# A change to a kernel

A Trainium2 kernel in Tile. Each change is traced through the code before it is run; then its result is given, and at the end why.

## The inputs

From the reference program:

~~~python
D_MODEL = 1024
BATCH = 1
SEQ = 512
DEPTH = 1
DEC_BATCH = 8
DEC_SEQ = 1
PAST_LEN = 4096
PAGE_SIZE = 128
POOL_WINDOWS = (2, 4, 8, 16)
N_POOL_GROUPS = len(POOL_WINDOWS)
POOL_GROUP_DIM = D_MODEL // 8
POOL_DIM = N_POOL_GROUPS * POOL_GROUP_DIM
POOL_STATE = max(POOL_WINDOWS) - 1
SSD_HEAD_DIM = 64
SSD_HEADS = D_MODEL // SSD_HEAD_DIM
SSD_DIM = SSD_HEADS * SSD_HEAD_DIM
SSD_GROUPS = 2
SSD_STATE = 128
SSD_CONV = 4
SSD_CHUNK = 128
CONV_DIM = SSD_DIM + 2 * SSD_GROUPS * SSD_STATE
MIX_DIM = POOL_DIM + SSD_DIM
IN_DIM = POOL_DIM + SSD_DIM + CONV_DIM + SSD_HEADS
FFN_DIM = 2816
EPS = 1e-6
kernel_name = "hymba_pool_ssd_macaron_step"
_drawn_inputs = setup_inputs
def setup_inputs(seed: int = 0) -> dict:
    key = jax.random.key(seed)
    ks = jax.random.split(key, 24)
    f32 = jnp.float32
    nrm = lambda k, shape, s: jax.random.normal(k, shape, f32) * s
    gain = lambda k, shape: 1.0 + 0.05 * jax.random.normal(k, shape, f32)
    dt0 = jnp.exp(jax.random.uniform(ks[13], (DEPTH, SSD_HEADS), f32,
                                     np.log(1e-3).astype(np.float32), np.log(1e-1).astype(np.float32)))
    return {
        "x_prompt": nrm(ks[0], (BATCH, SEQ, D_MODEL), 1.0),
        "x_sample": nrm(ks[1], (DEC_BATCH, DEC_SEQ, D_MODEL), 1.0),
        "state_pool": nrm(ks[2], (DEPTH, DEC_BATCH, POOL_STATE, POOL_DIM), 1.0),
        "state_conv": nrm(ks[3], (DEPTH, DEC_BATCH, SSD_CONV - 1, CONV_DIM), 1.0),
        "state_ssm": nrm(ks[4], (DEPTH, DEC_BATCH, SSD_HEADS, SSD_HEAD_DIM, SSD_STATE), 0.1),
        "ffn1_norm": gain(ks[5], (DEPTH, D_MODEL)),
        "ffn1_w_gate": nrm(ks[6], (DEPTH, D_MODEL, FFN_DIM), D_MODEL ** -0.5),
        "ffn1_w_up": nrm(ks[7], (DEPTH, D_MODEL, FFN_DIM), D_MODEL ** -0.5),
        "ffn1_w_down": nrm(ks[8], (DEPTH, FFN_DIM, D_MODEL), FFN_DIM ** -0.5),
        "mix_norm": gain(ks[9], (DEPTH, D_MODEL)),
        "w_in": nrm(ks[10], (DEPTH, D_MODEL, IN_DIM), D_MODEL ** -0.5),
        "w_pool": nrm(ks[11], (DEPTH, N_POOL_GROUPS, POOL_GROUP_DIM, POOL_GROUP_DIM), POOL_GROUP_DIM ** -0.5),
        "pool_scale": gain(ks[12], (DEPTH, POOL_DIM)),
        "conv_w": nrm(ks[14], (DEPTH, SSD_CONV, CONV_DIM), SSD_CONV ** -0.5),
        "conv_b": nrm(ks[15], (DEPTH, CONV_DIM), 0.01),
        "dt_bias": dt0 + jnp.log(-jnp.expm1(-dt0)),
        "a_log": jnp.log(jax.random.uniform(ks[16], (DEPTH, SSD_HEADS), f32, 1.0, 16.0)),
        "d_skip": gain(ks[17], (DEPTH, SSD_HEADS)),
        "ssd_norm": gain(ks[18], (DEPTH, SSD_DIM)),
        "w_out": nrm(ks[19], (DEPTH, MIX_DIM, D_MODEL), MIX_DIM ** -0.5),
        "ffn2_norm": gain(ks[20], (DEPTH, D_MODEL)),
        "ffn2_w_gate": nrm(ks[21], (DEPTH, D_MODEL, FFN_DIM), D_MODEL ** -0.5),
        "ffn2_w_up": nrm(ks[22], (DEPTH, D_MODEL, FFN_DIM), D_MODEL ** -0.5),
        "ffn2_w_down": nrm(ks[23], (DEPTH, FFN_DIM, D_MODEL), FFN_DIM ** -0.5),
        "final_norm": gain(jax.random.fold_in(key, 99), (D_MODEL,)),
    }
def setup_inputs(seed=0):
    import zlib
    import numpy as np
    out = dict(_drawn_inputs(seed))
    spreads = {}
    factors = {'pool_scale': 3.169, 'conv_b': 3.067, 'd_skip': 2.942, 'ffn2_norm': 3.977}
    for name, (base, spread) in spreads.items():
        noise = np.random.default_rng([zlib.crc32(name.encode()), seed]).standard_normal(out[name].shape)
        drawn = base * np.exp(spread * noise) if base else spread * noise
        out[name] = __import__('jax').numpy.asarray(drawn.astype(out[name].dtype))
    for name, factor in factors.items():
        out[name] = (out[name] * factor).astype(out[name].dtype)
    return out
~~~

## The kernel

This version passes the check below. Parts that the changes do not touch are left out, as marked.

~~~python
from collections import namedtuple
from contextlib import ExitStack, nullcontext
import numpy as np
import concourse.bass as bass
import concourse.tile as tile
from concourse import mybir
from concourse._compat import with_exitstack
F32 = mybir.dt.float32
F32R = mybir.dt.float32r
AF = mybir.ActivationFunctionType
ALU = mybir.AluOpType
PSUM = bass.MemoryType.PSUM
DRAM = bass.MemoryType.DRAM
P = 128
D = 1024
SEQ = 512
NS = 8
NT = SEQ + NS
HB = NT // 2
HALVES = (slice(0, HB), slice(HB, NT))
KD = D // P
# ... lines 22 to 29 left out
NX = 8
# ... lines 31 to 36 left out
TQ = HB // 4
QUARTERS = slice(0, HB // 2), slice(HB // 2, HB)
# ... lines 39 to 55 left out
for _n, _w in (("ffn1_norm", KD), ("mix_norm", KD), ("ffn2_norm", KD), ("final_norm", KD), ("pool_scale", 4),
# ... lines 57 to 61 left out
def tile_trunk_step(ctx: ExitStack, tc: tile.TileContext, ins: dict, outs: dict):
# ... lines 63 to 67 left out
    wp = ctx.enter_context(tc.tile_pool(name="wp", bufs=3, side="right"))
    tmp = ctx.enter_context(tc.tile_pool(name="tmp", bufs=2, side="right"))
# ... lines 70 to 73 left out
    vx = act.tile([P, NVEC + KD * NT], F32, tag="h", name="h")
    vec = vx[:, :NVEC]
    h = vx[:, NVEC:].rearrange("p (d t) -> p d t", d=KD)
# ... lines 77 to 82 left out
    def queued(*ins):
        stack = ExitStack()
        for i in ins:
            stack.enter_context(tc.issue_after(i))
        return stack
    raws = wp.tile([P, 2, 2, 1024], F32, tag="raw", bufs=1, name="raw")
    turns = []
    def raw_pair(name):
        if name != "2_2":
            turns.append(name)
        return raws[:, len(turns) % 2]
    half, ends, added = [], [], []
    def raw_tile(name):
# ... lines 96 to 98 left out
        return half.pop()
# ... lines 100 to 102 left out
    def weight_homes(n, name, hp, nb, tags):
        if hp is wp:
            popped = len(homes) > 1
            hp, nb, tags = homes.pop(0) if popped else homes[0]
            if third and not popped:
                third.append(name)
# ... lines 109 to 111 left out
    def split(src, n, name, hp, nb, tags, then=()):
        hi, lo = weight_homes(n, name, hp, nb, tags)
        h, l = hi, lo
        if len(src.shape) == 3:
            h, l = (t.rearrange("p (j c) -> p j c", j=src.shape[1]) for t in (hi, lo))
        cast = nc.scalar.copy(h, src)
        with queued(*then):
            low = nc.vector.tensor_tensor(out=l, in0=src, in1=h.bitcast(F32), op=ALU.subtract)
        ends[:] = cast.ins, low.ins
        return hi, lo
    def split_sums(src, nk, name, hp):
        if nk == 4:
            return split(src, 1024, name, hp, 2, ("shi", "slo"))
        parts = weight_homes(2 * nk * P, name, hp, 2, ("shi", "slo"))
        h, l = (t.rearrange("p (q j c) -> p q j c", q=2, j=nk) for t in parts)
        ends[:] = part(h, l, src)
        return parts
    def load_unit(src, n, name, then=()):
        raw = raw_tile(name)[:, :n]
        nc.sync.dma_start(out=raw, in_=src)
        return split(raw, n, name, wp, 3, ("whi", "wlo"), then)
    def mm3(ps, whi, wlo, xhi, xlo, start, stop, pin=False, **kw):
        first = nc.tensor.matmul(ps, whi, xhi, start=start, stop=False, **kw)
        if pin:
            tc.keep_in_program_order(first)
        nc.tensor.matmul(ps, whi, xlo, start=False, stop=False, **kw)
        nc.tensor.matmul(ps, wlo, xhi, start=False, stop=stop, **kw)
    def mm_low_last(ps, whi, wlo, xhi, xlo, start, pin=False, **kw):
        for k, w in enumerate(whi):
            for x in (xhi[k], xlo[k]):
                mm = nc.tensor.matmul(ps, w, x, start=start, stop=False, **kw)
                if pin:
                    tc.keep_in_program_order(mm)
                start = pin = False
        for k, w in enumerate(wlo):
            nc.tensor.matmul(ps, w, xhi[k], start=False, stop=k == len(wlo) - 1, **kw)
    def ws(w, k, m=P):
        return w[:, k * m : (k + 1) * m]
    def stat(name):
        return (act.tile([P, NT], F32, tag="acc", name=f"acc_{name}"),
                act.tile([P, NT], F32, tag="r", name=f"r_{name}"))
    def new_x(xp, name):
# ... lines 154 to 166 stand in the diff
            nc.scalar.activation(out=acc[:, hs], in_=h[:, d, hs], func=AF.Square)
# ... lines 168 to 176 stand in the diff
            nc.scalar.activation(out=nx[2], in_=h[:, d], func=AF.Square)
            return
        sq = home
        if home is None:
            sq = wx.tile([P, 2, HB], F32, tag="ac", bufs=3, name=f"sq_{name}_{d}").rearrange("p b t -> p (b t)")
        square = nc.scalar.activation(out=sq, in_=h[:, d], func=AF.Square)
        add = nc.vector.tensor_tensor(out=nx[2], in0=nx[2], in1=sq, op=ALU.add)
        return square.ins, add.ins
    def rstd(r, acc, hs, width, name, pin=False):
        ps = bank(f"psr_{name}")[:, : hs.stop - hs.start]
        for k, sq in enumerate(acc):
            mm = nc.tensor.matmul(ps, ones, sq, start=k == 0, stop=k == len(acc) - 1)
            if pin:
                tc.keep_in_program_order(mm)
        root = nc.scalar.activation(out=r[:, hs], in_=ps, func=AF.Sqrt, bias=eps, scale=1.0 / width)
        recip = nc.vector.reciprocal(out=r[:, hs], in_=r[:, hs])
        return root.ins, recip.ins
    def rstds(nx, name, pin=False):
        for b, hs in enumerate(HALVES):
            ends = rstd(nx[3], [nx[2][:, hs]], hs, D, f"{name}{b}", pin)
        return ends
    def new_xt(xp, name):
        return (xp.tile([P, KD // 2, 7, HB], F32R, tag="xth", name=f"xth_{name}"),
                xp.tile([P, KD // 2, 7, HB], F32R, tag="xtl", name=f"xtl_{name}"), *stat(name))
    def scaled(cell, norm, j, name, halves=False):
        xg = cell(f"xg_{name}{j}")
        for d, out in ((j, xg[:, 0::3]), (j + KD // 2, xg[:, 1:3])):
            hd = h[:, d].rearrange("p (b t) -> p b t", b=2)
            for s in (slice(0, 1), slice(1, 2)) if halves else (slice(0, 2),):
                nc.scalar.activation(out=out[:, s], in_=hd[:, s], func=AF.Copy, scale=v(norm, d))
# ... lines 207 to 214 left out
    def part_by_dma(hi, lo, s, home):
        nc.scalar.copy(hi, s)
        nc.scalar.activation(out=lo, in_=hi.bitcast(F32), func=AF.Copy, scale=-1.0)
        nc.gpsimd.dma_start(out=lo, in_=home, accum_op=ALU.add)
# ... lines 219 to 222 left out
    def prep_pair(nx, cell, xg, j, name, late=None):
        xth, xtl, _, _ = nx
# ... lines 225 to 228 left out
        parts(xg[:, 0:3], slice(0, 3))
        if late is not None:
            late.append(lambda: parts(xd, slice(3, 7)))
            return None
        return last.ins, *parts(xd, slice(3, 7))
    Down = namedtuple("Down", "c d")
    class Ffn:
        def __init__(self, nx, i, wx, gp, direct):
            self.nx, self.i, self.wx, self.gp, self.direct = nx, i, wx, gp, direct
# ... lines 238 to 241 left out
            self.dram, self.gs, self.pairs, self.few, self.later, self.held = {}, {}, {}, [], [], {}
            self.w, self.A, self.BE, self.ac, self.g, self.tg, self.raw, self.banks, self.behind, self.plain_kept = (
                {} for _ in range(10)
            )
        def plain_load(self, f, j=None, us=(0, 1), queue=nc.sync):
            if f not in self.raw:
                self.raw[f] = raw_pair(f"{self.i}_{f}")
            src = ins[f"w{self.i}gu"]
            for u in us:
                if j is None:
                    nc.sync.dma_start(out=self.raw[f][:, u], in_=src[2 * f + u])
                    continue
                q = (t.rearrange("p (q c) -> p q c", q=2)[:, :, j * P : j * P + P]
                     for t in (self.raw[f][:, u], src[2 * f + u]))
                queue.dma_start(out=next(q), in_=next(q))
        def plain(self, f, xg, j, us=(0, 1), pin=False):
            for u in us:
                if (f, u) not in self.banks:
                    n = f"P{self.i}_{f}{u}"
                    if f == 1 and u == 0:
                        bs = [ps[0].tile([P, 512], F32, tag="A", bufs=2, name=f"{n}{b}") for b in range(2)]
                    else:
                        t = ps[0].tile([P, 2, 512], F32, tag="BE", bufs=2, name=n)
                        bs = [t[:, 0], t[:, 1], t]
                    self.banks[f, u] = bs
                for q in range(2):
                    for b, slot in enumerate(((0, 1), (3, 2))):
                        mm = nc.tensor.matmul(self.banks[f, u][b][:, :HB], ws(self.raw[f][:, u], j + 4 * q),
# ... lines 270 to 273 left out
        def keep(self, f, us):
            for u in us:
                t = self.plain_kept[f, u] = self.gate_home(f) if u == 0 else self.wx.tile(
                    [P, 2, HB], F32, tag="ac", bufs=3, name=f"ac{self.i}_{f}")
                bs = self.banks[f, u]
                if len(bs) == 3:
                    copied = nc.scalar.copy(t, bs[2][:, :, :HB])
                else:
                    for b in range(2):
                        copied = nc.scalar.copy(t[:, b], bs[b][:, :HB])
# ... lines 284 to 295 left out
        def keep_last(self, f):
# ... lines 297 to 315 left out
            xd = self.nx[2].rearrange("p (b t) -> p b t", b=2)
# ... lines 317 to 323 left out
        def keep_g(self, f, tg):
# ... lines 325 to 327 left out
            if f >= self.folded:
                if not self.few:
                    self.few = self.cells(f"g{self.i}_{f}")
                g = self.few.pop().rearrange("p (a b) t -> p a b t", a=2)
# ... lines 332 to 335 left out
            if f % 2:
                gs = self.gs[f // 2] = self.new_gs(f"gs{f}")
                xg, xd = self.pairs[f - 1], self.nx[2].rearrange("p (b t) -> p b t", b=2)
# ... lines 339 to 347 left out
        def plain_out(self, f):
            tg = self.plain_kept[f, 0]
            scaled = nc.vector.tensor_tensor(out=tg, in0=tg, in1=self.nx[3].rearrange("p (b t) -> p b t", b=2),
# ... lines 351 to 354 left out
            if f and self.i == 1:
                self.later.append(lambda: self.keep_g(f, tg))
# ... lines 357 to 359 left out
        def load(self, f, first, then, by_dma):
            i, wx, src = self.i, self.wx, ins[f"w{self.i}gu"]
            n = f"{i}_{f}"
            raw = raw_pair(n)
            if isinstance(f, int):
                drams = [src[2 * f + u] for u in range(2)]
            else:
                lo, nk = f.c * CHUNKS[0], CHUNKS[f.c]
                raw = raw[:, :, : nk * P]
                drams = [ins[f"w{i}d"][2 * f.d + u, :, lo * P : (lo + nk) * P] for u in range(2)]
            self.dram[f] = drams
            for u in range(2):
                nc.sync.dma_start(out=raw[:, u], in_=drams[u])
            nw = raw.shape[-1]
            with queued(*first):
                if (f, 0) not in LOW_ON_DVE or (i, f) == (2, 2):
# ... lines 376 to 378 left out
                    with queued(*self.ahead(f)):
                        nc.scalar.copy(hi, raw[:, 0])
                    nc.scalar.activation(out=lo[:, n2:], in_=hi[:, n2:].bitcast(F32), func=AF.Copy, scale=-1.0)
                    nc.gpsimd.dma_start(out=lo[:, n2:], in_=drams[0][:, n2:], accum_op=ALU.add)
                    if n2:
                        nc.vector.tensor_tensor(out=lo[:, :n2], in0=raw[:, 0, :n2], in1=hi[:, :n2].bitcast(F32), op=ALU.subtract)
                else:
                    d1 = split(raw[:, 0], 1024, f"{n}a", wp, 3, ("whi", "wlo"))
            with queued(*then, *(ends if by_dma and i == 1 else ())):
                self.sums(f, n, src, raw, d1, by_dma)
        def ahead(self, f):
            at = BEHIND_COPY[self.i].get(f)
            return () if at is None else (self.copies[at],)
        def sums(self, f, n, src, raw, d1, by_dma):
# ... lines 393 to 398 left out
            if isinstance(f, int):
                halves = [raw[:, u].rearrange("p (q c) -> p q c", q=2) for u in range(2)]
                up0 = halves[1][:, 0].unsqueeze(1).to_broadcast([P, 2, 512])
                diag = bass.AP(up0.tensor, up0.offset - 1024, [up0.ap[0], (1536, 2), up0.ap[2]])
            else:
                halves = [raw[:, u].rearrange("p (j q c) -> p q j c", q=2, c=P) for u in range(2)]
                up0 = halves[1][:, 0].unsqueeze(1).to_broadcast([P, 2, nk, P])
                diag = bass.AP(up0.tensor, up0.offset - 1024, [up0.ap[0], (1024 + P, 2), *up0.ap[2:]])
                s1, s2 = (t if t is None else t.rearrange("p q (j c) -> p q j c", j=nk) for t in (s1, s2))
            if by_dma:
                low = src[2 * f + 1][:, :512].unsqueeze(1).to_broadcast([P, 2, 512])
                queue = nc.sync if i == 1 else nc.gpsimd
                queue.dma_start(out=s1[:, 0], in_=src[2 * f][:, :512])
                queue.dma_start(out=s1[:, 1], in_=src[2 * f + 1][:, 512:])
                nc.gpsimd.dma_start(out=s1, in_=low, accum_op=ALU.add)
            else:
                with queued(*((self.low,) if (i, f) in BEHIND_LOW else ())):
                    nc.vector.tensor_tensor(out=s1, in0=diag, in1=up0, op=ALU.add)
            s2 = halves[0] if s2 is None else s2
            nc.vector.tensor_tensor(out=s2[:, 0], in0=s1[:, 1], in1=halves[0][:, 0], op=ALU.add)
            nc.vector.tensor_tensor(out=s2[:, 1], in0=s2[:, 0], in1=halves[0][:, 1], op=ALU.add)
# ... lines 420 to 436 left out
        def quarter(self, f):
            src = self.held[f]
            n = f"{self.i}_{f}b"
            if self.qs is None:
# ... lines 441 to 444 left out
            if len(src.shape) == 3:
                nk = src.shape[1]
                h, l = (t[:, : nk * P].rearrange("p (j c) -> p j c", j=nk) for t in (hi, lo))
            if f in LOW_BY_DMA[self.i] and (f, 1) not in LOW_ON_DVE:
                part_by_dma(h, l, src, self.dram[f][1][:, 512:])
            else:
                part(h, l, src)
            self.w[f][4] = (hi, lo), range(4)
        def product(self, f, p):
            js = range(KD // 2 if isinstance(f, int) else CHUNKS[f.c] // 2)
            if f not in self.A:
# ... lines 456 to 460 left out
                self.ac[f] = [self.wx.tile([P, 2, HB], F32, tag="ac", bufs=3, name=f"ac{n}_{q}") for q in range(2)]
# ... lines 462 to 468 left out
            xth, xtl = self.nx[:2]
# ... lines 470 to 474 left out
            wh, wl = ([ws(w, k[j]) for j in js] for w in (whi, wlo))
            pin = self.i == 1 or f != 1
            if self.i == 2:
                mm_low_last(out[:, :HB], wh, wl, *xs, opens, pin, skip_group_check=True)
            else:
                for j in js:
                    mm3(out[:, :HB], wh[j], wl[j], xs[0][j], xs[1][j], opens and j == 0, j == js[-1],
                        pin=pin and j == 0, skip_group_check=True)
            a, c = self.ac[f]
# ... lines 484 to 486 left out
            if keep is not None:
                self.copied = nc.scalar.copy(keep, out[:, :HB]).ins
                self.copies[f, p] = self.copied
            if p == 7:
                nc.vector.tensor_tensor(out=c[:, 0], in0=c[:, 0], in1=c[:, 1], op=ALU.add)
        def sum(self, f):
            be, a = self.BE[f][:, :, :HB], self.ac[f][0]
            s = slice(0, 2) if f in self.whole else slice(1, 2)
            nc.vector.tensor_tensor(out=be[:, s], in0=be[:, s], in1=a[:, s], op=ALU.add)
            return be
        def gates(self, f):
            if not isinstance(f, int):
                last = f.c == len(CHUNKS) - 1
                td = self.wx.tile([P, 2, HB], F32, tag="ac", bufs=3, name=f"td{self.i}_{f.d}") if last else \
                    self.nx[2].rearrange("p (b t) -> p b t", b=2)
                r = self.nx[3].rearrange("p (b t) -> p b t", b=2)
                hd = h[:, 2 * f.d].rearrange("p (b t) -> p b t", b=2)
                a, c = self.ac[f]
                be = self.sum(f)
                nc.vector.scalar_tensor_tensor(out=td, in0=be, scalar=-0.5, in1=r, op0=ALU.mult, op1=ALU.mult)
                nc.vector.tensor_tensor(out=hd, in0=td, in1=hd, op=ALU.add)
# ... lines 508 to 512 left out
            nc.vector.tensor_tensor(out=self.tg[f], in0=be, in1=self.nx[3].rearrange("p (b t) -> p b t", b=2), op=ALU.mult)
        def silu(self, f):
            tg, c = self.tg[f], self.ac[f][1]
            with queued(self.copied):
# ... lines 517 to 526 left out
        def close(self, f):
            if not isinstance(f, int):
                r = self.nx[3].rearrange("p (b t) -> p b t", b=2)
                hd = h[:, 2 * f.d + 1].rearrange("p (b t) -> p b t", b=2)
                c = self.ac[f][1]
                nc.vector.scalar_tensor_tensor(out=c[:, 0], in0=self.A[f][:, :HB], scalar=0.5, in1=r[:, 0],
                                               op0=ALU.mult, op1=ALU.mult)
                nc.vector.tensor_tensor(out=hd, in0=c, in1=hd, op=ALU.add)
# ... lines 535 to 538 left out
        def scales(self, pin=False):
            return rstds(self.nx, f"f{self.i}", pin)
        def stream(self, before, last_chunk):
            tiles = []
            for f in range(self.direct, KF):
                tiles.append(f)
                if f and f <= self.folded and f % CHUNKS[0] == 0:
                    tiles.extend(Down(f // CHUNKS[0] - 1, d) for d in range(KD // 2))
            prev = None
            for t in tiles:
# ... lines 549 to 551 left out
                if prev is not None:
                    self.product(prev, 4)
                for k, p in enumerate((2, 5, 6, 3, 7) if t in (2, KF - 1) else (5, 6, 3, 7, 2)):
                    if k == 1 and prev is not None:
# ... lines 556 to 558 left out
                if t == 5 and self.later:
                    with queued(*ends[1:]):
                        self.later.pop()()
# ... lines 562 to 568 left out
            if wd is None:
# ... lines 570 to 572 left out
        def down(self, c, lo, hi, after):
            n = hi - lo
            banks, units = {}, {}
            def part(d, ks):
                if d not in units:
                    with queued(*(self.closed if after is not None and d == 2 else ())):
                        units[d] = load_unit(ins[f"w{self.i}d"][d, :, lo * P : hi * P], n * P, f"{self.i}d{d}_{c}")
                    n1 = f"dn{self.i}_{d}_{c}"
                    if after is not None and d == 4:
# ... lines 582 to 585 left out
                wh, wl = units[d]
                for b in range(2):
                    for k in ks:
                        g = self.g[lo + k]
                        mm3(banks[d][b], ws(wh, k), ws(wl, k), g[0][b], g[1][b], k == 0, k == n - 1)
            def done(d):
                t = self.wx.tile([P, 2, HB], F32, tag="ac", bufs=3, name=f"td{self.i}_{d}_{c}")
                hd = h[:, d].rearrange("p (b t) -> p b t", b=2)
                r = self.nx[3].rearrange("p (b t) -> p b t", b=2)
# ... lines 595 to 597 left out
                if after is None or d < KD - 2:
                    nc.vector.tensor_tensor(out=hd, in0=t, in1=hd, op=ALU.add)
                    if after is not None:
                        after(d, 0, slice(0, NT))
                    return
                for b, hs in enumerate(HALVES):
                    nc.vector.tensor_tensor(out=h[:, d, hs], in0=t[:, b], in1=h[:, d, hs], op=ALU.add)
                    after(d, b, hs)
            first = 0
            if after is not None:
# ... lines 608 to 614 left out
            for d in range(first, KD):
# ... lines 616 to 619 left out
                if d % 2:
# ... lines 621 to 624 left out
                    after(d - 1, 0, slice(0, NT))
                    self.product(t, 4)
                    self.close(t)
                    after(d, 0, slice(0, NT))
        def down_by_half(self, c, lo, after, wd):
            n = KF - lo
            banks, units = {}, []
            for d in range(KD):
                if d < STATES[2]:
                    next(self.states)
                src, name = ins[f"w{self.i}d"][d, :, lo * P :], f"{self.i}d{d}_{c}"
                raw = raw_tile(name)[:, : n * P]
                nc.sync.dma_start(out=raw, in_=src)
                if d < 4:
                    home = (wp, 3, ("whi", "wlo")) if d < 2 else (self.wx, 2, ("shi", "slo"))
                    units.append(split(raw, n * P, name, *home))
                    continue
                hi, lw = (wd.tile([P, n * P], F32R, tag=t, bufs=KD - 4, name=f"{t}_{name}") for t in ("dhi", "dlo"))
                nc.scalar.copy(hi, raw)
                nc.vector.tensor_tensor(out=lw, in0=raw, in1=hi.bitcast(F32), op=ALU.subtract)
                units.append((hi, lw))
            def part(d, b, ks):
# ... lines 647 to 654 left out
                wh, wl = units[d]
                for k in ks:
                    g = self.g[lo + k]
                    mm3(banks[d, b][:, :HB], ws(wh, k), ws(wl, k), g[0][b], g[1][b], k == 0, k == n - 1,
                        pin=b == 1 and k == 0 and d != 1)
            def done(d, b):
                hs = HALVES[b]
                t = self.wx.tile([P, 2, HB], F32, tag="ac", bufs=3, name=f"th{self.i}_{d}{b}")[:, 0]
                for c in QUARTERS if (d, b) == (KD - 1, 1) else (slice(0, HB),):
                    cs = slice(hs.start + c.start, hs.start + c.stop)
                    nc.vector.scalar_tensor_tensor(out=t[:, c], in0=banks[d, b][:, c], scalar=-0.5, in1=self.nx[3][:, cs],
                                                   op0=ALU.mult, op1=ALU.mult)
                    nc.vector.tensor_tensor(out=h[:, d, cs], in0=t[:, c], in1=h[:, d, cs], op=ALU.add)
# ... lines 668 to 670 left out
            for b in range(2):
                for d in range(KD):
                    part(d, b, range(n - 1, n) if b == 0 and d < 3 else range(n))
                    done(d, b)
    def ffn_psum(name):
        ps[0] = tc.alloc_tile_pool(name=name, bufs=2, space=PSUM, reuse_waits="tile")
    xt1 = pool("xt1", "left")
    wx1, g1 = pool("wx1", "right"), pool("g1", "right")
    homes[:] = [(wx1, 2, ("whi", "wlo"))]
    ffn_psum("ppf1")
    nx1 = new_xt(xt1, "f1")
    ffn1 = Ffn(nx1, 1, wx1, g1, 2)
    xg1, late = [], []
    room = [*ffn1.cells("x2"), *ffn1.cells("x1"), *ffn1.cells("x0")]
    spare = [t.bitcast(F32) for t in ffn1.cells("sq")]
    sqs = spare.pop().rearrange("p (a b) t -> p a (b t)", a=2)
    ffn1.pairs[2], ffn1.pairs[4] = spare
    def cell1(name):
        return room.pop().bitcast(F32)
# ... lines 690 to 692 left out
    def x_load(d):
        q = slice(NVEC + d * NT if d else 0, NVEC + (d + 1) * NT)
        nc.sync.dma_start(out=vx[:, q], in_=ins["x"][:, q])
    for j in range(KD // 2):
# ... lines 697 to 699 left out
        x_load(j + KD // 2)
        ffn1.plain_load(1, j, (0,))
        with tc.high_priority():
            xg1.append(scaled(cell1, "ffn1_norm", j, "f1", not j))
        with tc.high_priority() if j else nullcontext():
            for d in (j, j + KD // 2):
                squared = squares(nx1, wx1, d, "f1", sqs[:, d // 4])
        last = j == KD // 2 - 1
# ... lines 708 to 713 left out
        for k in ((0,), (1,), (), (2, 3))[j]:
            with queued(*squared) if k == 2 else nullcontext():
                prep_pair(nx1, cell1, xg1[k], k, "f1", late if k > 1 else None)
    ffn1.plain_load(1, us=(1,))
    with tc.high_priority():
        with queued(root):
            ffn1.keep(0, (0, 1))
        with queued(root):
            late.pop(0)()
        with queued(root, recip):
            late.pop()()
    for j in range(KD // 2):
        ffn1.plain(1, xg1[j], j, (1,))
    with tc.high_priority(), queued(root):
        ffn1.keep(1, (0,))
    with tc.high_priority():
        ffn1.behind[2] = ((ffn1.plain_out(0),),) * 2 + (True,)
    ffn1.plain_out(1)
    nx2, xa = [], []
    def before1():
        xt1.release()
        w3 = pool("w3", "left")
        homes[:] = [*homes, (w3, 2, ("whi", "wlo"))]
        third.extend([[w3_tile(t, F32R, t) for t in ("thi", "tlo")], "pair"])
        xa.append(pool("xa", "left"))
    def after1(d, b, hs):
# ... lines 740 to 747 stand in the diff
    ps[0].release()
    f2 = {}
    def open_f2():
        ps[0].release()
        ffn_psum("ppf2")
        f2["wx"], f2["xt"] = pool("wx2", "right"), pool("xt2", "right")
        f2["xg"] = pool("xg2", "right")
        f2["ffn"] = Ffn(new_xt(f2["xt"], "f2"), 2, f2["wx"], None, 1)
    def cell2(name):
        return f2["xg"].tile([P, 4, HB], F32, tag="g", bufs=4, name=name)
    def fin(d, b, hs):
        nx = f2["ffn"].nx
        if b:
            with tc.high_priority():
                squares(nx, f2["wx"], d, "f2")
        j = d - KD // 2
        if j >= 0 and b:
            f2[j] = scaled(cell2, "ffn2_norm", j, "f2")
    def fill(j):
# ... lines 767 to 769 left out
        last = j == KD // 2 - 1
# ... lines 771 to 773 left out
        f2["ends"] = prep_pair(f2["ffn"].nx, cell2, f2[j], j, "f2")
# ... lines 775 to 777 left out
    ps[0] = tc.alloc_tile_pool(name="ppm", bufs=8, space=PSUM, reuse_waits="tile")
# ... lines 779 to 785 left out
    with tc.high_priority():
        with queued(f2["copied"], f2["ends"][2]):
            f2["ffn"].scales()
        f2["ffn"].behind[2] = (f2["ends"][0],), (f2["ffn"].plain_out(0),), True
    last = act.tile([P, NT], F32, tag="acc", name="acc_last")
    res = []
    def before2():
        f2["xt"].release()
        f2["hg"] = pool("hg", "right")
        res.append(f2["hg"].tile([P, KD, NT], F32, tag="hg", name="hg"))
        res.append(f2["hg"].tile([P, HB], F32, tag="rl", name="r_last"))
        res.append(f2["hg"].tile([TQ, 4], F32, tag="rt", name="r_tok"))
        res.append(f2["hg"].tile([TQ, TQ], F32, tag="idt", name="idt"))
# ... lines 799 to 801 left out
    def square(d, cs):
        late.append(tmp.tile([P, HB], F32, tag="ta", name=f"sq_last{d}{cs.start}")[:, : cs.stop - cs.start])
        nc.scalar.activation(out=late[-1], in_=h[:, d, cs], func=AF.Square)
    def after2(d, b, hs):
# ... lines 806 to 808 left out
        elif b and todo:
            todo.pop(0)()
        if b and d == KD - 2:
            square(d, hs)
        elif b and d == KD - 1:
            for c in QUARTERS:
                square(d, slice(hs.start + c.start, hs.start + c.stop))
        else:
            sumsq(last, d, hs, f"l{d}{b}")
        end = (d, b) == (KD - 1, 1)
        with queued(*((finish(1),) if end else ())):
            nc.scalar.activation(out=hg[:, d, hs], in_=h[:, d, hs], func=AF.Copy, scale=v("final_norm", d))
        if end:
            while todo:
                todo.pop(0)()
    def finish(b):
        hs, hg, rl, rt, idt = HALVES[b], *res
        acc = last[:, hs]
        if b:
            sums = bank("psl1")[:TQ, :4]
            for k, sq in enumerate((acc, late[0], None)):
                for q in range(4):
                    s = late[1 + q // 2][:, q % 2 * TQ :][:, :TQ] if sq is None else sq[:, q * TQ : (q + 1) * TQ]
# ... lines 832 to 838 left out
        else:
            ps = bank(f"psl{b}")[:, :HB]
            nc.tensor.matmul(ps, ones, acc, start=True, stop=True)
# ... lines 842 to 859 left out
def mixer(tc, ins, outs, e):
    nc = tc.nc
    cst, act, wp, tmp, dr, pool = (e[x] for x in ("cst", "act", "wp", "tmp", "dr", "pool"))
    ones, queued, squared = e["ones"], e["queued"], tuple(e["added"])
    bank, load_unit, mm3, mm_low_last, ws, v, rstd, rstds, vec, h, nx2, raw_tile, open_f2, fin, fill = (
        e[x] for x in ("bank", "load_unit", "mm3", "mm_low_last", "ws", "v", "rstd", "rstds", "vec", "h", "nx2", "raw_tile",
                       "open_f2", "fin", "fill"))
    xh, xl, _, r = nx2[0]
    xa = e["xa"][0]
    mp = pool("mx", "right")
    ident = mp.tile([P, P], F32, tag="ident", name="ident")
    nc.sync.dma_start(out=ident, in_=ins["ident"])
    tri = mp.tile([P, P], F32, tag="tri", name="tri")
    nc.sync.dma_start(out=tri, in_=ins["tri"])
    sel = mp.tile([P, NH], F32, tag="sel", name="sel")
    for g in range(4):
        nc.sync.dma_start(out=sel[32 * g : 32 * g + 32], in_=ins["sel"][:32])
    rcnt = mp.tile([P, PAST], F32, tag="rcnt", name="rcnt")
    nc.sync.dma_start(out=rcnt, in_=ins["rcnt"])
    hv = mp.tile([P, 2, NH], F32, tag="hv", name="hv")
    nc.sync.dma_start(out=hv, in_=ins["hv"])
    spool = mp.tile([P, 4, NS, PAST], F32, tag="spool", name="spool")
    nc.sync.dma_start(out=spool, in_=ins["state_pool"])
    sconv = mp.tile([P, 12, NS, 3], F32, tag="sconv", name="sconv")
    nc.sync.dma_start(out=sconv, in_=ins["state_conv"])
    X = mp.tile([P, NX, NT], F32, tag="X", name="X")
    BC = mp.tile([P, 4, NT], F32, tag="BC", name="BC")
# ... lines 887 to 903 stand in the diff
        return bs
    def evac(bs, buf, off, soff, sstep):
        nb = SEQ - HB
        nc.vector.tensor_tensor(out=buf[:, off : off + HB], in0=bs[0][:, :HB], in1=r[:, :HB], op=ALU.mult)
        nc.vector.tensor_tensor(out=buf[:, off + HB : off + SEQ], in0=bs[1][:, :nb], in1=r[:, HB:SEQ], op=ALU.mult)
        nc.vector.tensor_tensor(out=buf[:, soff : soff + sstep * (NS - 1) + 1 : sstep], in0=bs[1][:, nb:HB],
                                in1=r[:, SEQ:NT], op=ALU.mult)
    raw = raw_tile("dt")
    wdt, w32 = (t.rearrange("p (k h) -> p k h", k=KD) for t in (raw[:, : KD * NH], raw[:, -KD * 32 :]))
    e["third"].append("dt")
    nc.sync.dma_start(out=wdt, in_=ins["w_dt"])
    nc.gpsimd.memset(w32, 0.0)
    mix = vec[:, VEC["mix_norm"] : VEC["mix_norm"] + KD]
    nc.vector.tensor_tensor(out=w32[:, :, :NH], in0=wdt, in1=mix.unsqueeze(2).to_broadcast([P, KD, NH]), op=ALU.mult)
    dtb = [bank(f"dt{b}") for b in range(2)]
    dv = mp.tile([P, NT], F32, tag="h0", bufs=4, name="dv")
    def step_scale():
        for b, hs in enumerate(HALVES):
            for k in range(KD):
                g = slice(32 * (k % 4), 32 * (k % 4) + 32)
# ... lines 924 to 926 left out
        rstds(nx2[0], "mx", True)
        for b, hs in enumerate(HALVES):
# ... lines 929 to 933 left out
    def token_dt():
        ps = bank("psdv")
        for c in range(NC + 1):
            n = min(CH, NT - c * CH)
# ... lines 938 to 941 left out
        nc.vector.tensor_tensor(out=v_[:, :NC], in0=ps[:, : NC * NH].rearrange("p (c h) -> p c h", c=NC),
                                in1=hv[:, 0:1].to_broadcast([P, NC, NH]), op=ALU.add)
        nc.vector.tensor_tensor(out=v_[:NS, NC], in0=ps[:NS, NC * NH : (NC + 1) * NH], in1=hv[:NS, 0], op=ALU.add)
# ... lines 945 to 948 left out
        nc.vector.tensor_scalar(out=s_, in0=e_, scalar1=2.0, scalar2=None, op0=ALU.add)
# ... lines 950 to 953 left out
        for c in (15, 13, 11, 9, 7, 5, 3):
            nc.vector.scalar_tensor_tensor(out=e_, in0=e_, scalar=2.0 / c, in1=q_, op0=ALU.add, op1=ALU.mult)
        nc.vector.scalar_tensor_tensor(out=e_, in0=e_, scalar=2.0, in1=s_, op0=ALU.add, op1=ALU.mult)
        nc.vector.scalar_tensor_tensor(out=dt, in0=v_, scalar=0.0, in1=e_, op0=ALU.max, op1=ALU.add)
# ... lines 958 to 975 left out
    def conv(i, bs, dst):
        U = cv[0].tile([P, LP], F32, tag="cu", bufs=6, name=f"U{i}")
        A = cv[0].tile([P, LP], F32, tag="cu", bufs=6, name=f"A{i}")
        nc.gpsimd.memset(U[:, 0:3], 0.0)
        us = U[:, SAMPLE_U:LU].rearrange("p (b j) -> p b j", j=4)
        nc.gpsimd.tensor_copy(us[:, :, 0:3], sconv[:, i])
        evac(bs, U, 3, SAMPLE_U + 3, 4)
        n = LU - 3
        def w(j):
            return v("conv_w", 4 * i + j)
        nc.scalar.activation(out=A[:, :n], in_=U[:, 0:n], func=AF.Identity, scale=w(0), bias=v("conv_b", i))
        for j in range(1, 4):
            nc.vector.scalar_tensor_tensor(out=A[:, :n], in0=U[:, j : j + n], scalar=w(j), in1=A[:, :n],
                                           op0=ALU.mult, op1=ALU.add)
        nc.scalar.activation(out=dst[:, :SEQ], in_=A[:, :SEQ], func=AF.Silu)
        silu = nc.scalar.activation(out=dst[:, SEQ:NT], in_=A[:, SEQ + 3 : SEQ + 3 + 4 * NS : 4], func=AF.Silu)
        held["silu"] = (silu.ins,)
        nc.gpsimd.tensor_copy(ncp[:, i], U[:, SEQ : SEQ + 3])
        nc.gpsimd.tensor_copy(sconv[:, i], us[:, :, 1:4])
    cv, held, zbox = [None], {}, []
    catp = mp.tile([P, 2, 4, NT], F32R, tag="catp", name="catp")
    wph = mp.tile([P, NT], F32R, tag="wph", name="wph")[:, :512]
    wpo = mp.tile([P, 512], F32R, tag="wpo", name="wpo")
    def pool_weights():
        wpl = raw_tile("wpl")[:, :512]
        nc.sync.dma_start(out=wpl, in_=ins["w_pool"])
        nc.scalar.copy(wph, wpl)
        nc.vector.tensor_tensor(out=wpo, in0=wpl, in1=wph.bitcast(F32), op=ALU.subtract)
    def pooling(g):
        w = WINDOWS[g]
        bs = inproj(ins["w_in"][12 + g], f"p{g}")
        if zbox:
            spare = zbox[0][:, 4:].rearrange("p a b -> p (a b)")
            homes = [spare[:, k * LP : (k + 1) * LP] for k in range(3)]
        else:
            homes = [cv[0].tile([P, LP], F32, tag="cu", bufs=6, name=f"PU{g}")]
        U = homes[0]
        us = U[:, SAMPLE_P:LP].rearrange("p (b j) -> p b j", j=16)
        nc.gpsimd.memset(U[:, 0:PAST], 0.0)
        nc.gpsimd.tensor_copy(us[:, :, 0:PAST], spool[:, g])
        evac(bs, U, PAST, SAMPLE_P + PAST, 16)
        cur, step = U, 1
        while step < w:
            if zbox:
                nxt = homes[2 if cur is homes[1] else 1]
            else:
                nxt = cv[0].tile([P, LP], F32, tag="cu", bufs=6, name=f"PW{g}_{step}")
            lo = 2 * step - 1
            nc.gpsimd.tensor_tensor(out=nxt[:, lo:LP], in0=cur[:, lo:LP], in1=cur[:, lo - step : LP - step], op=ALU.add)
            cur, step = nxt, 2 * step
        first = slice(PAST, PAST + w - 1)
        sx = slice(SAMPLE_P + PAST, LP, 16)
# ... lines 1028 to 1031 left out
        def centre():
            for q in (slice(PAST + w - 1, PAST + SEQ), sx):
                nc.vector.scalar_tensor_tensor(out=cur[:, q], in0=cur[:, q], scalar=1.0 / w, in1=U[:, q],
                                               op0=ALU.mult, op1=ALU.subtract)
            for q, t in ((slice(PAST, PAST + SEQ), slice(0, SEQ)), (sx, slice(SEQ, NT))):
# ... lines 1037 to 1039 left out
                held.setdefault("catp", []).append(low.ins)
# ... lines 1041 to 1054 left out
    junk = act.tile([P, NT], F32, tag="acc", name="junk")[:, :P]
# ... lines 1056 to 1068 left out
    def sample_bc():
        bcs = bank("bcs")
        for j in range(4):
            nc.tensor.transpose(bcs[:NS, j * P : (j + 1) * P], BC[:, j, SEQ:NT], ident)
# ... lines 1073 to 1076 left out
        nc.vector.tensor_tensor(out=sbc, in0=BC[:, 0:2, SEQ:NT], in1=BC[:, 2:4, SEQ:NT], op=ALU.mult)
        nc.tensor.matmul(dots, ones, sbc.rearrange("p g b -> p (g b)"), start=True, stop=True)
        nc.scalar.copy(sbc, dots.rearrange("p (g b) -> p g b", g=2))
    def sample_x(g):
        gs = slice(4 * g, 4 * g + 4)
        nc.vector.tensor_tensor(out=sxdt[:, gs], in0=sdt[:, gs], in1=X[:, gs, SEQ:NT], op=ALU.mult)
    def sample(b, g, reduce):
# ... lines 1084 to 1089 left out
        if reduce:
            tc.keep_in_program_order(
                nc.vector.tensor_reduce(out=ysm[:, 4 * g : 4 * g + 4, b], in_=h0, axis=mybir.AxisListType.X, op=ALU.add))
# ... lines 1093 to 1097 left out
    def sample_y(g):
        gs = slice(4 * g, 4 * g + 4)
# ... lines 1100 to 1102 left out
        nc.vector.tensor_tensor(out=ysm[:, gs], in0=ysm[:, gs], in1=xb, op=ALU.add)
    f2 = e["f2"]
    def new_states(room):
# ... lines 1106 to 1118 left out
        for i, (b, g) in enumerate(todo):
            if not ahead:
                ahead.append(load(b, g))
            yield
            while i + len(ahead) < len(todo) and len(ahead) < 2 + 2 * ("hg" in f2):
                ahead.append(load(*todo[i + len(ahead)]))
            br, hs = ahead.pop(0)
# ... lines 1126 to 1129 left out
            for q in range(4):
# ... lines 1131 to 1133 left out
                tc.keep_in_program_order(
                    nc.vector.scalar_tensor_tensor(out=hs[:, q], in0=hs[:, q], scalar=sdec[:, j, b : b + 1],
                                                   in1=o[:, q], op0=ALU.mult, op1=ALU.add))
# ... lines 1137 to 1141 left out
    def ssd_a(c, g):
        cs = slice(c * CH, (c + 1) * CH)
        pb = bank(f"pb{c}{g}")
        nc.tensor.transpose(pb[:, :P], BC[:, g, cs], ident)
        nc.tensor.matmul(pb[:, P : 2 * P], BC[:, g, cs], BC[:, 2 + g, cs], start=True, stop=True)
# ... lines 1147 to 1173 left out
        with queued(*(held["silu"] if (c, g) == (3, 0) else ())):
# ... lines 1175 to 1181 left out
        with queued(*(held["catp"] if (c, g) == (0, 0) else ())):
            nc.vector.tensor_tensor(out=G, in0=G, in1=scm.unsqueeze(1).to_broadcast([P, 8, P]), op=ALU.mult)
        pair[c, g] = bt, xdt, xw, G, E, cd
    def ssd_b(c, g):
        cs = slice(c * CH, (c + 1) * CH)
        bt, xdt, xw, G, E, cd = pair[c, g]
        if c > 0:
            yo = bank(f"yo{c}{g}")
            for q in range(4):
                nc.tensor.matmul(yo[:, q * P : (q + 1) * P], hst[:, g, q * P : (q + 1) * P], BC[:, 2 + g, cs],
# ... lines 1192 to 1200 left out
        else:
            hv8 = hst[:, g].rearrange("p (a b) -> p a b", a=8)
            nc.gpsimd.tensor_tensor(out=hv8, in0=hv8, in1=cd.unsqueeze(2).to_broadcast([P, 8, 64]), op=ALU.mult)
            nc.vector.tensor_tensor(out=hst[:, g], in0=pst, in1=hst[:, g], op=ALU.add)
        yr = yd.rearrange("p (q l) -> p q l", q=4)
        if c > 0:
            nc.vector.tensor_tensor(out=E, in0=yo.rearrange("p (q l) -> p q l", q=4), in1=E, op=ALU.mult)
            nc.vector.tensor_tensor(out=E, in0=yr, in1=E, op=ALU.add)
            yr = E
        for q in range(4):
            nc.vector.scalar_tensor_tensor(out=X[:, 4 * g + q, cs], in0=X[:, 4 * g + q, cs],
                                           scalar=v("d_skip", 4 * g + q), in1=yr[:, q], op0=ALU.mult, op1=ALU.add)
    def zproj(j):
        if not zbox:
            zbox.append(cv[0].tile([P, NX, NT], F32, tag="zs", name="zs"))
        bs = inproj(ins["w_in"][16 + j], f"z{j}")
        for b, hs in enumerate(HALVES):
            nc.vector.tensor_tensor(out=zbox[0][:, j, hs], in0=bs[b][:, :HB], in1=r[:, hs], op=ALU.mult)
    def wout(cat, j, d2, fin=None):
        src, name = ins["w_out"][j, d2], f"wo{j}{d2}"
        if (j, d2) in OUT_LOW_BY_DMA:
            raw = raw_tile(name)
            nc.sync.dma_start(out=raw, in_=src)
            wh, wl = e["weight_homes"](1024, name, wp, 3, ("whi", "wlo"))
            e["part_by_dma"](wh, wl, raw, src)
        else:
            wh, wl = load_unit(src, 1024, name, (*behind.get((j, d2), ()), *rows[-5:-4]) if (j, d2) == (2, 2)
                               else behind.get((j, d2), ()))
        for d in (2 * d2, 2 * d2 + 1):
            for b, hs in enumerate(HALVES):
# ... lines 1231 to 1235 left out
                mm_low_last(ps[:, :HB], *([ws(w, k) for k in i] for w in (wh, wl)),
                            *([cat[:, q, k, hs] for k in range(4)] for q in range(2)), True)
                rows.append(nc.vector.tensor_tensor(out=h[:, d, hs], in0=ps[:, :HB], in1=h[:, d, hs], op=ALU.add).ins)
                if fin is not None:
                    fin(d, b, hs)
    cats, behind, rows = {}, {}, []
    def gate(g):
        zs = zbox[0]
        gs = slice(4 * g, 4 * g + 4)
# ... lines 1245 to 1247 left out
        for q in range(4):
            i = 4 * g + q
            nc.vector.scalar_tensor_tensor(out=X[:, i, SEQ:NT], in0=X[:, i, SEQ:NT], scalar=v("d_skip", i),
                                           in1=ysm[:, i], op0=ALU.mult, op1=ALU.add)
            nc.vector.tensor_tensor(out=zs[:, i], in0=X[:, i], in1=zs[:, i], op=ALU.mult)
    def gate_out(g):
        zs = zbox[0]
        ry = mp.tile([P, NT], F32, tag="wph", name=f"yr{g}")
        for q in range(4):
            nc.scalar.activation(out=X[:, 4 * g + q], in_=zs[:, 4 * g + q], func=AF.Square)
        for n in (2, 1):
            sq = X[:, 4 * g : 4 * g + n]
            nc.vector.tensor_tensor(out=sq, in0=sq, in1=X[:, 4 * g + n : 4 * g + 2 * n], op=ALU.add)
        for b, hs in enumerate(HALVES):
            ends = rstd(ry, [X[:, 4 * g, hs]], hs, 512, f"y{g}{b}")
        lows = []
        cat = cats[g] = xa.tile([P, 2, 4, NT], F32R, tag="xa", bufs=2, name=f"catg{g}")
        for q in range(4):
            i = 4 * g + q
            gn = v("ssd_norm", i)
            nc.vector.tensor_tensor(out=zs[:, i], in0=zs[:, i], in1=ry, op=ALU.mult)
            nc.scalar.activation(out=cat[:, 0, q], in_=zs[:, i], func=AF.Copy, scale=gn)
            low = nc.vector.scalar_tensor_tensor(out=cat[:, 1, q], in0=zs[:, i], scalar=gn,
                                                 in1=cat[:, 0, q].bitcast(F32), op0=ALU.mult, op1=ALU.subtract)
            lows.append(low.ins)
        if g:
            behind.update({(2, 0): (ends[1],), (2, 2): (lows[-1],)})
    smp = [(b, g) for g in range(2) for b in range(NS)]
    def samples(n, reduce=False):
        for _ in range(n):
            sample(*smp.pop(0), reduce)
    pooled, box = [], {}
    def ssd(c):
        return c % NC, c // NC
    def outs_a():
        nc.sync.dma_start(out=outs["ncp"], in_=ncp)
        nc.sync.dma_start(out=outs["ncs"], in_=sconv)
        nc.sync.dma_start(out=outs["npp"], in_=npp)
        nc.sync.dma_start(out=outs["nps"], in_=spool)
    stages = {
        "b": lambda j: conv(8 + j, inproj(ins["w_in"][j], f"bc{j}"), BC[:, j]),
        "x": lambda j: conv(j, inproj(ins["w_in"][4 + j], f"x{j}"), X[:, j]),
        "d": lambda j: box.update(dta=token_dt()) if j == 0 else (token_acs(box["dta"]), sample_decay()) if j == 1 else head_acs(),
        "v": lambda j: pool_weights(),
        "y": lambda j: sample_bc(),
        "k": lambda j: sample_exp(),
        "X": sample_x,
        "p": lambda j: pooled.append(pooling(j)),
        "c": lambda j: pooled[j][0](),
        "m": lambda j: pooled[j][1](),
        "s": samples,
        "r": lambda n: samples(n, True),
        "A": lambda j: ssd_a(*ssd(j)),
        "B": lambda j: ssd_b(*ssd(j)),
        "z": zproj,
        "o": lambda j: wout(catp, 0, j),
        "G": gate,
        "H": gate_out,
        "g": lambda j: wout(cats[0], 1, j),
        "h": lambda j: wout(cats[1], 2, j, fin),
        "n": fill,
        "e": lambda j: outs_a(),
    }
    def run(plan):
# ... lines 1312 to 1329 left out
def _layout(i):
# ... lines 1331 to 1333 left out
    x = _feat(x).reshape(P, KD * NT)
# ... lines 1335 to 1338 left out
    w = i["w_in"][0]
    pool, z, xs, bc, dt = np.split(w, [512, 1536, 2560, 3072], axis=1)
    a["w_in"] = _units(np.concatenate([bc, xs, pool, z], axis=1))
    a["w_dt"] = c(dt.reshape(KD, P, NH).transpose(1, 0, 2))
# ... lines 1343 to 1346 left out
    for n in VEC:
# ... lines 1348 to 1355 left out
        cols.append(t)
# ... lines 1357 to 1366 left out
_OUTS = {"y": (P, KD, NT), "npp": (P, 4, PAST), "ncp": (P, 12, 3), "nsp": (P, D), "nps": (P, 4, NS, PAST),
         "ncs": (P, 12, NS, 3), "nss": (P, NS, NX, P)}
def kernel(**inputs):
# ... lines 1370 to 1373 left out
    ins = {n[3:]: nc.dram_tensor(n, a.shape, mybir.dt.from_np(a.dtype), kind="ExternalInput").ap()
# ... lines 1375 to 1394 left out
~~~

## The check

Each version is built for the chip and then run in the instruction-level simulator with its race detector on. The run must end, and the outputs must be finite and agree with the reference within bounds. A version can fail by a data race, a semaphore race, a deadlock, NaN or inf, wrong values, a read of memory that it has not written, or a refusal by the build. The simulator fills memory that was never written with NaN and refuses most reads of bytes that still belong to an earlier tile. Tile gives a tile its slot at its first write; tiles of one tag take their slots in the order in which the code first writes them, while other ready work may be reordered; a deadlock over slots is found when the kernel is built.

## Change 1, to the kernel above

~~~diff
--- before.py
+++ after.py
@@ -154,13 +154,14 @@
         xh = xp.tile([P, KD, NT], F32R, tag="xa", bufs=2, name=f"xh_{name}")
         xl = xp.tile([P, KD, NT], F32R, tag="xa", bufs=2, name=f"xl_{name}")
         return xh, xl, *stat(name)
-    def prep(nx, norm, d, hs, name, home=None):
+    def prep(nx, norm, d, hs, name, home=None, later=False):
         xh, xl, acc, _ = nx
         g = v(norm, d)
         nc.scalar.activation(out=xh[:, d, hs], in_=h[:, d, hs], func=AF.Copy, scale=g)
         nc.vector.scalar_tensor_tensor(out=xl[:, d, hs], in0=h[:, d, hs], scalar=g, in1=xh[:, d, hs].bitcast(F32),
                                        op0=ALU.mult, op1=ALU.subtract)
-        sumsq(acc, d, hs, name, home)
+        if not later:
+            sumsq(acc, d, hs, name, home)
     def sumsq(acc, d, hs, name, home=None):
         n = hs.stop - hs.start
         if d == 0:
@@ -168,9 +169,6 @@
         else:
             sq = tmp.tile([P, HB], F32, tag="ta", name=f"sq_{name}_{d}") if home is None else home
             nc.scalar.activation(out=sq[:, :n], in_=h[:, d, hs], func=AF.Square)
-            if home is not None:
-                nc.gpsimd.dma_start(out=acc[:, hs], in_=sq[:, :n], accum_op=ALU.add)
-                return
             added[:] = [nc.vector.tensor_tensor(out=acc[:, hs], in0=acc[:, hs], in1=sq[:, :n], op=ALU.add).ins]
     def squares(nx, wx, d, name, home=None):
         if d == 0:
@@ -740,8 +738,16 @@
         if not nx2:
             nx2.append(new_x(xa[0], "mx"))
         wide = hs.stop - hs.start == NT
-        prep(nx2[0], "mix_norm", d, hs, f"mx{d}{b}", wx1.tile(
-            [P, 2, HB], F32, tag="ac", bufs=3, name=f"sq_mx{d}").rearrange("p b t -> p (b t)") if wide and d else None)
+        later = wide and d > 1
+        prep(nx2[0], "mix_norm", d, hs, f"mx{d}{b}", square_home(d) if wide and d == 1 else None, later)
+        if later:
+            squares_due.append(d)
+        if (d, b) == (KD - 1, 1):
+            for e in squares_due:
+                sumsq(nx2[0][2], e, slice(0, NT), f"mx{e}", square_home(e))
+    squares_due = []
+    def square_home(d):
+        return wx1.tile([P, 2, HB], F32, tag="ac", bufs=3, name=f"sq_mx{d}").rearrange("p b t -> p (b t)")
     ffn1.stream(before1, after1)
     g1.release()
     wx1.release()
@@ -887,17 +893,16 @@
     npp = mp.tile([P, 4, PAST], F32, tag="npp", name="npp")
     ncp = mp.tile([P, 12, 3], F32, tag="ncp", name="ncp")
     def inproj(src, name):
-        if name in ("bc0", "bc1"):
+        if name == "bc1":
             raw = raw_tile(f"in{name}")
             nc.sync.dma_start(out=raw, in_=src)
             wh, wl = e["weight_homes"](1024, f"in{name}", e["wp"], 3, ("whi", "wlo"))
-            with queued(*(squared if name == "bc1" else ())):
-                e["part_by_dma"](wh, wl, raw, src)
+            e["part_by_dma"](wh, wl, raw, src)
         else:
             wh, wl = load_unit(src, D, f"in{name}", squared if name == "bc2" else ())
         bs = [bank(f"in{name}{b}") for b in range(2)]
         for b, hs in enumerate(HALVES):
-            if b and name == "bc0":
+            if not b and name == "bc1":
                 step_scale()
             for k in range(KD):
                 mm3(bs[b][:, :HB], ws(wh, k), ws(wl, k), xh[:, k, hs], xl[:, k, hs], k == 0, k == KD - 1)
~~~

### Trace

1. The hunks, in order.
- Hunk 1: `prep` gains `later`, and `sumsq(acc, d, hs, name, home)` is skipped when it is set. This touches `acc` (pool `act`, tag "acc", [128, 520] fp32).
- Hunk 2: `sumsq` loses the GpSimd accumulate DMA and its `return`. Calls with a `home` now add on VectorE and set `added`.
- Hunk 3: `after1` defers the squares of wide calls with `d > 1` into `squares_due` and runs them at `(d, b) == (7, 1)`. Their homes are `wx1` tiles of tag "ac", bufs=3, [128, 2, 260].
- Hunk 4: in `inproj`, "bc0" moves to `load_unit`, and "bc1" loses its `queued(*squared)`.
- Hunk 5: `step_scale()` moves from half 1 of "bc0" to half 0 of "bc1". It contains `rstds(nx2[0], "mx", True)`, the writer of `r`.

2. Calls of `after1`, with HB = 260 and NT = 520. In `done(d)`, d = 0..5 call `after(d, 0, slice(0, NT))`, so they are wide. For d = 6 and 7 the call is `after(d, b, hs)` per half, which is not wide. A second branch near line 621 makes only wide calls with b = 0. The lines that choose between the branches (608 to 624) are left out. By the printed `done`, (7, 1) is reached last.

3. The sum of squares, trip by trip.
- d = 0: `later` is false and home is None. `activation(out=acc[:, hs], ..., Square)` writes all 520 columns.
- d = 1: the home is `square_home(1)`. `sq[:, :520]` is written on ScalarE and then added on VectorE.
- d = 2..5: these are deferred, so `squares_due = [2, 3, 4, 5]`.
- d = 6 and 7: four calls use `tmp` tiles [128, 260] with n = 260.
- At (7, 1): four calls `sumsq(nx2[0][2], e, slice(0, NT), ...)` follow.

Is any row counted twice or dropped? Rows 0 to 7 each enter once over columns 0..519. The loop variable `e` is local to `after1`. `squares_due` and `square_home` are defined before `ffn1.stream(before1, after1)` runs.

4. Operand legality and freshness. The add is `tensor_tensor(out=acc, in0=acc, in1=sq[:, :n])`, fp32 in SBUF, with both inputs starting at partition 0. The home is [128, 520] after the rearrange, which fits n = 520. Does `h[:, e]` change between `done(e)` and the deferred square? The next writer is `wout` in the mixer, which is traced later, so the square reads the same values. The removed DMA takes only its own completion wait with it, and Tile tracks the VectorE add on `acc` instead.

5. Slots of tag "ac". The order of first writes is now td0, td1, sq_mx1, the tiles of d = 2..7, then sq_mx2..sq_mx5. Can a deferred home wait on a slot that nothing frees? sq_mx2 needs a slot from an earlier td tile, whose readers are the `h` adds traced before it. sq_mx5 needs a slot from sq_mx2 or an earlier tile, which its own add frees. Every release precedes its taker in code order, so there is no cycle. The homes are allocated inside `stream`, before `wx1.release()`.

6. `added` is still a single instruction, now the add for e = 5. `squared = tuple(e["added"])` is used only as `then` for "bc2", which queues a later VectorE subtract behind an earlier add. That is a forward edge. Dropping it for "bc1" removes a NoSync ordering hint, not a data dependency.

7. "bc0" goes through `load_unit(src, D, "inbc0", ())`. It takes `raw_tile`, loads by `nc.sync`, and calls `split(raw, n, name, wp, 3, ("whi", "wlo"), then)`. That makes one `raw_tile` call and one `weight_homes` call with the same arguments as the old branch, so the rotation of homes is unchanged. `hi` and `lo` are fully written before `mm3` reads them.

8. The moved writer of `r`. The mixer takes `xh, xl, _, r = nx2[0]`. That `r` comes from `stat("mx")` as `act.tile([P, NT], F32, tag="r", name="r_mx")`, a new tile. Who writes it? `rstds(nx2[0], "mx", True)` calls `rstd(nx[3], ...)`, whose `activation(out=r[:, hs], ..., Sqrt)` and `reciprocal` are the only printed writers. `prep` unpacks it as `_` and never touches it. `rstds` is called only from `step_scale`, and `step_scale` is now called only inside `inproj` for "bc1".

9. Who reads `r` first? The stage is `"b": lambda j: conv(8 + j, inproj(ins["w_in"][j], f"bc{j}"), BC[:, j])`. `conv` calls `evac(bs, U, 3, SAMPLE_U + 3, 4)`, which has `in1=r[:, :HB]`, `in1=r[:, HB:SEQ]` and `in1=r[:, SEQ:NT]`. The stage traces `inproj` and `conv` together, so nothing can come between them. The plan string and `run` (lines 1312 to 1329) are left out.

The passing version fixes the order partly. There `step_scale` sat inside "bc0", and every `evac` reads `r`, so b0 came before every other stage that evacuates, b1 included. The diff does not touch the plan.

10. The new trace, in order.
- b0: `inproj("bc0")` issues 2 × 8 `mm3` groups. `not b and name == "bc1"` is false both times, so there is no `step_scale`.
- `conv(8, ...)` then traces `evac`, which reads `r[:, 0:260]`, `r[:, 260:512]` and `r[:, 512:520]` of r_mx.
- b1: `step_scale()` runs, and only here is r_mx first written.

Does a line close this? Tile derives dependencies from the access history in trace order. The three reads come before any write, so they get no producer, and the later Sqrt write is ordered after them as a write-after-read. `conv` has no deferral in the printed lines, since `evac` is called directly in its body. The reads therefore precede the write on every schedule.

11. What the read meets. r_mx has no write at that point, and tag "r" was used earlier by r_f1 from `new_xt(xt1, "f1")`. The bytes are either unwritten or still belong to r_f1, and by the check the simulator refuses most reads of an earlier tile's bytes, likely this VectorE operand read too. Tile gives a slot at the first write, so the build might also object to a reader with no writer. The Trainium skill does not say how that case is handled, and the finding does not rest on it. If the read were let through, `BC[:, 0]` would carry NaN or the wrong scale, which is a later consequence of the same read.

12. The remaining place is PSUM. `step_scale` now opens its banks (`dtb`, two `psr_mx`) while the two "inbc1" banks are allocated and the two "inbc0" banks await `evac`. That is at most 2 + 2 + 2 + 2 = 8 against `bufs=8` of "ppm". The "inbc0" banks are freed by `evac`, which no longer waits on `rstds`, so no slot cycle follows from the printed lines.

13. Weighing. Steps 2 to 7 and 12 close without a fault. The fault of steps 8 to 11 is certain on every schedule: the first `evac`, for "bc0", reads r_mx before `rstds` writes it. It ranks first, ahead of any NaN or wrong value it would cause downstream. A refusal at build time and a slot cycle from the `pin=True` edges are only possibilities that depend on unprinted behaviour. The forecast is a failure by a read of memory that the tile has not written, at `in1=r[:, :HB]` in `evac`.

Verdict before the run: it reads memory that it has not written, or goes out of bounds (chance of passing: 4 in 100).

### Result

The version read memory that it had not written, or went out of bounds.

~~~text
RuntimeError: Attempt to read data for sbuf tensor r_mx_3968 (id: 394) accessed memory that's potentially conflicting with
  - r_f1_90 (line 152, id: 13)
~~~

## Trying a fix

Steps 8 to 11 found this fault. `r_mx` is the tile that `evac` reads for "bc0" before `step_scale`, now in "bc1", writes it; `r_f1` is the earlier tag "r" tile. The fix traces the scale inside "bc0", here after both halves, before `evac`.

~~~diff
--- before.py
+++ after.py
@@ -903,8 +903,8 @@
         bs = [bank(f"in{name}{b}") for b in range(2)]
         for b, hs in enumerate(HALVES):
-            if not b and name == "bc1":
-                step_scale()
             for k in range(KD):
                 mm3(bs[b][:, :HB], ws(wh, k), ws(wl, k), xh[:, k, hs], xl[:, k, hs], k == 0, k == KD - 1)
+        if name == "bc0":
+            step_scale()
         return bs
     def evac(bs, buf, off, soff, sstep):
~~~

`rstds` now writes all 520 columns of `r_mx` before the first `evac` is traced, while both "bc0" product groups still come before the scale. Two "bc0", two `dtb` and two `psr` banks make 6 of 8. The deferred squares and the cast paths stay. The remaining risks are a slot cycle or a dropped square in left-out lines, or an order that the moved pins make impossible; none follows from printed lines. Chance of passing: 85 in 100.

The patched version passed the check.

The run confirms that `r_mx` must be written before the "bc0" `evac` is traced; the patched version was not run on a chip. The patch cures the fault and gives up one part of the change, the scale inside "bc1". The old place, half 1 of "bc0", would also trace the writer first. The deferred squares and the new cast path of "bc0" passed only together with it, so no hunk is proven alone.

## Why change 1 failed

The rule comes from the check: a tile gets its slot at its first write, and most reads of bytes that still belong to an earlier tile are refused, this one included. Before the change, `step_scale()` inside `inproj("bc0")` put the writer ahead of the same `evac` lines.

A chip would be harmed too (not run): by the code, `BC[:, 0]` would be scaled by stale bytes, likely the norm factor of the first FFN.

The trace in hindsight. Steps 8 to 10 decided it. Step 8 is false in saying that `rstds` is called only from `step_scale`: `Ffn.scales` calls it too, but on `self.nx`, so the finding for the mixer's tile stands. Step 6 is wrong that dropping `queued(*squared)` for "bc1" removes an ordering hint: `added` holds a VectorE add, `issue_after` adds edges only from instructions on that engine, and the printed lines of `part_by_dma` issue only on ScalarE and GpSimd. Its conclusion that no data dependency is lost stands. Step 12 counts the two "inbc1" banks as allocated when `step_scale` runs, but a tile gets its slot at its first write, and `mm3` writes them only after that call; 8 remains an upper bound for the banks that the step lists. Step 1 lists five hunks where the diff has four, since its last two are one. Step 9 inferred from the passing version that b0 comes before b1, since the plan is left out; the refused read agrees with it. Step 2 rested on left-out branch lines, and step 12 on the left-out `bank`. The result settles step 11: the build accepted a reader traced before its writer, and the bytes belonged to the earlier tile. It also settles step 13: no slot cycle stopped the build. The patched version keeps the hunks of steps 3 to 7, which supports their closing in the simulator.

To carry over. When a change moves the first write of a tile to a later place in the code, find the first traced reader of that tile, here `evac` inside `conv`, and check that the writer is still traced before it.
